# A change to a kernel

A Trainium2 kernel in raw Bass for eight cores. Each change is traced through the code before it is run; then its result is given, and at the end why.

## The inputs

From the reference program:

~~~python
D_MODEL = 1024
BATCH = 1
SEQ = 2048
DEPTH = 1
CHUNK = 64
HEAD_DIM = 64
ROPE_THETA = 10000.0
EPS = 1e-6
NEG_INF = -1e30
SWA_Q_HEADS = 8
SWA_KV_HEADS = 2
SWA_GROUP = SWA_Q_HEADS // SWA_KV_HEADS
SWA_WINDOW = 128
SWA_WINDOW_CHUNKS = SWA_WINDOW // CHUNK
SWA_Q_W = SWA_Q_HEADS * HEAD_DIM
SWA_KV_W = SWA_KV_HEADS * HEAD_DIM
SGU_GROUPS = 4
SGU_GROUP_WIDTH = 64
SGU_WIDTH = SGU_GROUPS * SGU_GROUP_WIDTH
SGU_BLOCK = 128
MEM_LEN = 256
MEM_HEADS = 4
MEM_WIDTH = MEM_HEADS * HEAD_DIM
N_BRANCHES = 3
D_FF = 4 * D_MODEL
IN_COLS = SWA_Q_W + 2 * SWA_KV_W + 2 * SGU_WIDTH + MEM_WIDTH
MIX_WIDTH = SWA_Q_W + SGU_WIDTH + MEM_WIDTH
IN_SPLITS = (SWA_Q_W, SWA_Q_W + SWA_KV_W, SWA_Q_W + 2 * SWA_KV_W,
             SWA_Q_W + 2 * SWA_KV_W + 2 * SGU_WIDTH)
kernel_name = 'hybrid_chunk_causal_gated_block'
_drawn_inputs = setup_inputs
def setup_inputs(seed: int = 0) -> dict:
    key = jax.random.key(seed)
    ks = jax.random.split(key, 24)
    f32 = jnp.float32
    nrm = lambda k, shp, scale: jax.random.normal(k, shp, f32) * scale
    gain = lambda k, shp: 1.0 + 0.02 * jax.random.normal(k, shp, f32)
    x = jax.random.normal(ks[0], (BATCH, SEQ, D_MODEL), f32)
    mem = jax.random.normal(ks[1], (BATCH, MEM_LEN, D_MODEL), f32)
    offset = jax.random.randint(ks[2], (BATCH,), 0, 65536, dtype=jnp.int32)
    positions = (offset[:, None] + jnp.arange(SEQ, dtype=jnp.int32)[None, :]).astype(jnp.int32)
    w_branch = jnp.concatenate([
        nrm(ks[13], (DEPTH, SWA_Q_W, D_MODEL), SWA_Q_W ** -0.5),
        nrm(ks[14], (DEPTH, SGU_WIDTH, D_MODEL), SGU_WIDTH ** -0.5),
        nrm(ks[15], (DEPTH, MEM_WIDTH, D_MODEL), MEM_WIDTH ** -0.5)], axis=1)
    return {
        'x': x,
        'mem': mem,
        'positions': positions,
        'attn_norm_g': gain(ks[3], (DEPTH, D_MODEL)),
        'w_in': nrm(ks[4], (DEPTH, D_MODEL, IN_COLS), D_MODEL ** -0.5),
        'swa_sinks': nrm(ks[5], (DEPTH, SWA_Q_HEADS), 1.0),
        'sgu_ln_g': gain(ks[6], (DEPTH, SGU_WIDTH)),
        'sgu_ln_b': nrm(ks[7], (DEPTH, SGU_WIDTH), 0.02),
        'sgu_w_s': nrm(ks[8], (DEPTH, SGU_GROUPS, SGU_BLOCK, SGU_BLOCK), SGU_BLOCK ** -0.5),
        'sgu_b_s': 1.0 + nrm(ks[9], (DEPTH, SGU_GROUPS, SGU_BLOCK), 0.1),
        'mem_norm_g': gain(ks[10], (DEPTH, D_MODEL)),
        'w_mem_kv': nrm(ks[11], (DEPTH, D_MODEL, 2 * MEM_WIDTH), D_MODEL ** -0.5),
        'w_gate': nrm(ks[12], (DEPTH, D_MODEL, N_BRANCHES * D_MODEL), D_MODEL ** -0.5),
        'b_gate': nrm(ks[16], (DEPTH, N_BRANCHES * D_MODEL), 0.02),
        'w_branch': w_branch,
        'w_out': nrm(ks[17], (DEPTH, D_MODEL, D_MODEL), D_MODEL ** -0.5),
        'ffn_norm_g': gain(ks[18], (DEPTH, D_MODEL)),
        'w_ff1': nrm(ks[19], (DEPTH, D_MODEL, D_FF), D_MODEL ** -0.5),
        'w_ff2': nrm(ks[20], (DEPTH, D_FF, D_MODEL), D_FF ** -0.5),
        'final_norm_g': gain(ks[21], (D_MODEL,)),
    }
def setup_inputs(seed=0):
    import zlib
    import numpy as np
    out = dict(_drawn_inputs(seed))
    spreads = {}
    factors = {'attn_norm_g': 4.737,
     'swa_sinks': 64.0,
     'sgu_ln_g': 22.508,
     'sgu_ln_b': 21.743,
     'mem_norm_g': 8.0,
     'b_gate': 8.0,
     'ffn_norm_g': 12.668,
     'final_norm_g': 7.593,
     'sgu_b_s': 3.725}
    for name, (base, spread) in spreads.items():
        noise = np.random.default_rng([zlib.crc32(name.encode()), seed]).standard_normal(out[name].shape)
        drawn = base * np.exp(spread * noise) if base else spread * noise
        out[name] = __import__('jax').numpy.asarray(drawn.astype(out[name].dtype))
    for name, factor in factors.items():
        out[name] = (out[name] * factor).astype(out[name].dtype)
    return out
~~~

## The kernel

This version passes the check below. Parts that the changes do not touch are left out, as marked.

~~~python
import concourse.bass as bass
from concourse import mybir
from contextlib import ExitStack
F32 = mybir.dt.float32
F32R = mybir.dt.float32r
I32 = mybir.dt.int32
ACT = mybir.ActivationFunctionType
ALU = mybir.AluOpType
AX = mybir.AxisListType
CORES = 8
P = 128
D = 1024
KC = D // P
SEQ = 2048
T = SEQ // CORES
CH = 64
HALO = CH
TH = HALO + T
NCH = T // CH
NT = T // P
MEM = 256
MT = MEM // P
EPS = 1e-6
SCALE = CH ** -0.5
GELU_C, GELU_S = 0.044715, 0.7978845608028654
MASKED = -1e31
WINDOWS = (0, HALO, TH - P)
FIRST, TOGETHER = 4, 4
PAIR = 2 * TH + 2 * TOGETHER * P
ATTEND = 0
Q_S, V_S, U_S, Z_S, QM_S = 4, 5, 6, 8, 10
PROJ, MEM_STRIPS, GATES, BRANCH, OUT, QUARTERS = 12, 4, 24, 8, 8, 4
# ... lines 33 to 37 left out
STRIPS = FF0 + QUARTERS * 2 * KC
HALVED = FIRST
RAW_SLOTS, W_SLOTS = 4, 4
WARM = 8
LO_AHEAD = W_SLOTS - 1
C_GATTN, C_GMEM, C_GFFN, C_GFIN = 0, 8, 16, 24
C_BGATE = 32
C_SINK = 56
C_INVF, C_SIGN, C_HALFPI, C_MASK = 60, 61, 62, 63
GAINS = 64
C_BS = GAINS
C_LNG = C_BS + 2 * P
C_LNB = C_LNG + 256
C_WS = C_LNB + 256
C_ALL = C_WS + 4 * P
ST_MAX, ST_NEGM, ST_SINKEXP, ST_SUM, ST_RDEN = 0, 4, 8, 12, 16
ST_BN, ST_LN, ST_LNRSTD = 20, 32, 36
ST_MS, ST_RSTD, ST_MEM_MS, ST_MEM_RSTD, ST_Y_MS, ST_Y_RSTD = 40, 44, 48, 50, 52, 54
ST_X1_SUM, ST_R2, ST_Y_SUM = 56, 58, 60
ST_QSCALE = 48 + 16
TWO_PI_PARTS = (6.28125, 0.00193023681640625, 5.062669515609741e-06, 7.6936233e-09)
ROUND = 12582912.0
def build(nc, xw, memT, early, weights, small, gfin, yT):
    ctx = ExitStack()
    with ctx:
        def sb(name, shape, dt=F32):
            return ctx.enter_context(nc.sbuf_tensor(name, shape, dt))
        def sem(name):
            return ctx.enter_context(nc.semaphore(name))
# ... lines 67 to 69 left out
        RAW = [sb(f"RAW{j}", [P, D]) for j in range(RAW_SLOTS)]
        W_hi = [sb(f"W_hi{j}", [P, D], F32R) for j in range(W_SLOTS)]
        W_lo = [sb(f"W_lo{j}", [P, D], F32R) for j in range(W_SLOTS)]
        XW = sb("XW", [P, GAINS + FIRST * PAIR])
        mem_x = sb("mem_x", [P, KC * MEM])
        G = sb("G", [P, GATES * T])
        C = sb("C", [P, C_ALL - GAINS])
        HB = sb("HB", [P, GATES])
        EARLY = sb("EARLY", [P, TH + P], I32)
# ... lines 79 to 85 left out
        KM, VM = sb("KM", [P, 2 * MEM]), sb("VM", [P, MT * 256])
        v_tok = sb("v_tok", [P, NCH * P])
        probsT, ff_rows = sb("probsT", [P, 1024]), sb("ff_rows", [P, 4 * T])
        st = sb("st", [P, 66])
        neg_sink = sb("neg_sink", [P, 4])
        mh, one = sb("mh", [P, 1]), sb("one", [P, 1])
        PS = ctx.enter_context(nc.psum_tensor("PS", [P, 8 * 512], F32))
        def bank(i, n=512, o=0):
            return PS[:, 512 * i + o:512 * i + o + n]
# ... lines 95 to 106 left out
        x2 = G[:, KC * T:2 * KC * T].rearrange("p (t c) -> p t c", t=NT)
        x1_tok = G[:, 2 * KC * T:3 * KC * T].rearrange("p (t c) -> p t c", t=NT)
        gain_row = mem_x[:, 0:D]
# ... lines 110 to 117 left out
        y_stored = [sem(f"y_stored{j}") for j in range(4)]
        gain_loaded = sem("gain_loaded")
        early_loaded, rest_loaded = (sem(n) for n in ("early_loaded", "rest_loaded"))
        names = """half_hi half_lo w_hi w_lo strip_done act_evicted dve_evicted setup hb_ready power_set warm_set
            x_hi h_ready x_squared x_sum x_stat x_ms x_rstd x_rows_ready x_spread x_rstd_ready
            mem_hi mem_ready mem_squared mem_sum mem_stat mem_ms mem_rstd mem_rows_ready mem_spread mem_rstd_ready
            angle_step angle trig rope_scaled q_scaled k_swapped k_step k_ready q_swapped q_step q_ready
            v_turned v_copied z_step z_y_ready z_tanh z_ready
            ln_stat ln_var ln_step ln_rstd ln_x ln_gx ln_ready sgu_mixed sgu_bias sgu_o sgu_hi sgu_ready
            scored masked row_max neg_max shifted exp_done den_done rden_done p_ready turned probsT_copied pv_done o_hi o_ready
            gate_ready term_ready merged_sum merged_hi merged_ready
            x1_ready hf_hi hf_ready x1_turned x1_copied x1_sum x1_ms r2_ready
            ff1_evicted hid_hi hid_sq hid_ready first_done x2_ready x2_sum x2_sums x2g_ready
            x2_ms y_rstd y_ready""".split()
        sig = {n: sem(n) for n in names}
        def place(h):
            return 2 * (h % 2) + h // 2
        def acc(half, t):
            return bank(4 + 2 * half + t)
        ff1_strip = lambda q, j: FF0 + q * 2 * KC + j
        ff2_strip = lambda q, m: FF0 + q * 2 * KC + KC + m
        hidden = lambda q: (M_hi, M_lo) if q % 2 == 0 else (O_hi, O_lo)
        def dve_evictions(s):
            return s - V_S + 1 - (MEM0 - QM_S if s >= MEM0 else 0)
        program = ctx.enter_context(nc.Block())
        @program.sync
        def _(sp):
            def load(s):
                if s >= FIRST + RAW_SLOTS:
                    sp.wait_ge(sig["w_lo"], s - RAW_SLOTS - FIRST + 1)
                sp.dma_start(RAW[s % RAW_SLOTS][:], weights[s - FIRST, :, :]).then_inc(raw_loaded[s % RAW_SLOTS], 16)
            half = KC * MEM // 2
            for j in range(FIRST):
                part = slice(GAINS + j * PAIR if j else 0, GAINS + (j + 1) * PAIR)
                sp.dma_start(XW[:, part], xw[:, part]).then_inc(first_loaded[j], 16)
            load(4)
            load(5)
            sp.dma_start(EARLY[:], early[:, :]).then_inc(early_loaded, 16)
            for s in range(6, 8):
                load(s)
            for j in range(2):
                part = slice(j * half, (j + 1) * half)
                sp.dma_start(mem_x[:, part], memT[:, part]).then_inc(mem_loaded[j], 16)
                load(8 + j)
            sp.dma_start(C[:], small[:, :]).then_inc(rest_loaded, 16)
            for s in range(10, FF0 + 4):
                load(s)
            sp.wait_ge(sig["turned"], NCH + NT)
            sp.dma_start(gain_row, gfin[0:1, :].partition_broadcast(P).squeeze(1)).then_inc(gain_loaded, 16)
            for s in range(FF0 + 4, STRIPS):
                load(s)
            for j in range(4):
                half, t = j % 2, j // 2
                sp.wait_ge(sig["y_ready"], j + 1)
                sp.dma_start(yT[:, 512 * j:512 * (j + 1)], x2[:, t, 512 * half:512 * (half + 1)]).then_inc(y_stored[j], 16)
            for j in range(4):
                sp.wait_ge(y_stored[j], 16)
        @program.tensor
        def _(pe):
            def product(s, k, out, hi, lo, start, stop, shared=False):
                w = slice(k * P, (k + 1) * P)
                wh, wl = W_hi[s % W_SLOTS][:, w], W_lo[s % W_SLOTS][:, w]
                pe.matmul(out, wh, hi, start=start, stop=False, skip_group_check=shared)
                pe.matmul(out, wh, lo, start=False, stop=False, skip_group_check=shared)
                return pe.matmul(out, wl, hi, start=False, stop=stop, skip_group_check=shared)
            def strip(s, out, src, pitch, first, width):
                pe.wait_ge(sig["w_lo"], s - HALVED + 1)
                for k in range(KC):
                    t = slice(k * pitch + first, k * pitch + first + width)
                    last = product(s, k, out, src[0][:, t], src[1][:, t], k == 0, k == KC - 1)
                last.then_inc(sig["strip_done"], 1)
            def bank_free(s):
                if s <= U_S:
                    pe.wait_ge(sig["act_evicted"], {V_S: 2, U_S: 1}[s])
                    return
                last = s - 4 if s - 2 in (Z_S, Z_S + 1, MEM0, MEM0 + 1) else s - 2
                if QM_S <= last < MEM0:
                    pe.wait_ge(sig["act_evicted"], last - QM_S + 6)
                else:
                    pe.wait_ge(sig["dve_evicted"], dve_evictions(last))
            def by_token(s, half, out, src, pitch, first, ready=None):
                pe.wait_ge(sig["w_lo"], s - HALVED + 1)
                for i in range(KC // 2):
# ... lines 201 to 213 left out
            def turn(out, in_):
                return pe.transpose(out, in_, ident)
            def spread(rows, out, starts, name):
                for j, t in enumerate(starts):
                    last = turn(out[:, t:t + P], rows[:, j * P:(j + 1) * P])
                last.then_inc(name, 1)
            def token_stat(src, out, starts, name):
                for j, t in enumerate(starts):
                    last = pe.matmul(out[:, j:j + 1], src[:, t:t + P], one[:], start=True, stop=True)
                last.then_inc(name, 1)
            H, O, M = (H_hi, H_lo), (O_hi, O_lo), (M_hi, M_lo)
# ... lines 225 to 238 left out
            def proj(s):
                if s >= V_S:
                    bank_free(s)
                at, width = (0, TH) if s == V_S else (HALO, T)
                strip(s, bank(4 if s == Q_S else s % 2, width), H, TH, at, width)
# ... lines 244 to 289 left out
            def swa_turn(n):
                pe.wait_ge(sig["p_ready"], (n + 1))
                for c in range(4):
                    last = turn(bank(4)[:, c * P:(c + 1) * P], probs[n % 2][:, c * P:(c + 1) * P])
                last.then_inc(sig["turned"], 1)
            def swa_pv(n):
                pe.wait_ge(sig["probsT_copied"], n + 1)
                if n == 0:
                    pe.wait_ge(sig["v_copied"], 1)
                pe.wait_ge(sig["o_ready"], n)
                for kv in range(2):
                    last = pe.matmul(bank(7)[CH * kv:CH * kv + CH, 0:256], v_tok[:, n * P + CH * kv:n * P + CH * kv + CH],
                                     probsT[:, 256 * kv:256 * kv + 256], start=True, stop=True)
                last.then_inc(sig["pv_done"], 1)
# ... lines 304 to 322 left out
            def mem_turn(t):
                pe.wait_ge(sig["p_ready"], (NCH + t + 1))
                for j in range(4 * MT):
                    last = turn(PS[:, 2048 + j * P:2048 + (j + 1) * P], probs[t % 2][:, j * P:(j + 1) * P])
                last.then_inc(sig["turned"], 1)
# ... lines 328 to 376 left out
            def strip_pair(s, outs, src, ready, late):
                for first, end in ((0, KC - late), (KC - late, KC)):
                    for j in range(2):
# ... lines 380 to 386 left out
                        if end == KC:
                            last.then_inc(sig["strip_done"], 1)
            pe.wait_ge(sig["dve_evicted"], dve_evictions(GATE0 + GATES - 1))
            strip_pair(OUT0, (bank(0, T), bank(1, T)), M, sig["merged_ready"], 2)
# ... lines 391 to 393 left out
            def ff1_bank(i):
                return bank((i + 2) % 3, T)
            def ff1(q):
                for j in range(KC):
                    i = q * KC + j
                    if i == 0:
                        pe.wait_ge(sig["x1_ready"], OUT - 1)
                        strip_pair(FF0, (ff1_bank(0), ff1_bank(1)), H, sig["hf_ready"], 1)
                    elif i >= 2:
                        if i == 2:
                            pe.wait_ge(sig["x1_ready"], OUT)
                        else:
                            pe.wait_ge(sig["ff1_evicted"], i - 2)
                        strip(ff1_strip(q, j), ff1_bank(i), H, T, 0, T)
                    if i == 3:
                        turn_x1()
            def turn_x1():
                for half in range(2):
                    for t in range(NT):
                        for j in range(4):
                            at = (4 * half + j) * T + t * P
                            last = turn(acc(half, t)[:, j * P:(j + 1) * P], x1[:, at:at + P])
                        last.then_inc(sig["x1_turned"], 1)
            def ff2(q):
                hi, lo = hidden(q)
                if q == 0:
                    pe.wait_ge(sig["x1_copied"], 4)
                for m in range(KC):
                    s, half, pair = ff2_strip(q, m), m // 4, m % 4
                    wh, wl = W_hi[s % W_SLOTS], W_lo[s % W_SLOTS]
                    pe.wait_ge(sig["w_lo"], s - HALVED + 1)
                    for t in range(NT):
                        for i in range(2):
                            k = 2 * pair + i
                            if half == 0 and t == 0:
                                pe.wait_ge(sig["hid_ready"], q * KC + k + 1)
                            tokens, cols = slice(k * T + t * P, k * T + (t + 1) * P), slice(512 * i, 512 * (i + 1))
                            begin, end = q == 0 and k == 0, q == QUARTERS - 1 and k == KC - 1
                            pe.matmul(acc(half, t), hi[:, tokens], wh[:, cols], start=begin, stop=False)
                            pe.matmul(acc(half, t), hi[:, tokens], wl[:, cols], start=False, stop=False)
                            last = pe.matmul(acc(half, t), lo[:, tokens], wh[:, cols], start=False, stop=end)
                        if t == 0 and q == QUARTERS - 1 and pair == 3:
                            last.then_inc(sig["first_done"], 1)
                    last.then_inc(sig["strip_done"], 1)
            for q in range(QUARTERS):
                ff1(q)
                ff2(q)
        @program.scalar
        def _(act):
            def split_hi(s):
                if s >= STRIPS:
                    return
                act.wait_ge(raw_loaded[s % RAW_SLOTS], 16 * (s // RAW_SLOTS))
                act.wait_ge(sig["strip_done"], s - W_SLOTS + 1)
                act.activation(W_hi[s % W_SLOTS][:], RAW[s % RAW_SLOTS][:], ACT.Copy).then_inc(sig["w_hi"], 1)
            def mean_square(src, c, n, name):
                act.activation(st[:, c:c + n], src, ACT.Copy, scale=1.0 / D, bias=EPS).then_inc(name, 1)
            def mem_hi(k):
                t = slice(k * MEM, (k + 1) * MEM)
                if k % 4 == 0:
                    act.wait_ge(mem_loaded[k // 4], 16)
                act.activation(M_hi[:, t], mem_x[:, t], ACT.Copy, scale=col(C_GMEM + k)).then_inc(sig["mem_hi"], 1)
            def x_hi(k):
                t = slice(k * TH, (k + 1) * TH)
                if k % 2 == 0:
                    act.wait_ge(first_loaded[k // 2], 16)
                act.activation(H_hi[:, t], x_at(k), ACT.Copy, scale=col(C_GATTN + k)).then_inc(sig["x_hi"], 1)
            def half_hi(k):
                j, part = k // 2, slice(k % 2 * TOGETHER * P, (k % 2 + 1) * TOGETHER * P)
                act.activation(W_hi[j][:, part], first_w(j)[:, part], ACT.Copy).then_inc(sig["half_hi"], 1)
            def evict(i):
                s = FIRST - 1 if i < TOGETHER else Q_S + i - TOGETHER
                act.wait_ge(sig["strip_done"], s + 1)
                dst = q_raw[:, i - 1, :] if i else k_raw[:]
                act.activation(dst, bank(i, T if i else TH), ACT.Copy).then_inc(sig["act_evicted"], 1)
            def evict_qm(j):
                act.wait_ge(sig["strip_done"], QM_S + j + 1)
                act.activation(qm[:, j * T:(j + 1) * T], bank((QM_S + j) % 2, T), ACT.Copy).then_inc(sig["act_evicted"], 1)
            def x_squares(j):
                t = slice(2 * j * TH, 2 * (j + 1) * TH)
                act.activation(x_sq[:, t], pairs[:, j, 0:2 * TH], ACT.Square).then_inc(sig["x_squared"], 1)
            def mem_squares(j):
                t = slice(2 * j * MEM, 2 * (j + 1) * MEM)
                if j % 2 == 0:
                    act.wait_ge(mem_loaded[j // 2], 16)
                act.activation(mem_sq[:, t], mem_x[:, t], ACT.Square).then_inc(sig["mem_squared"], 1)
# ... lines 480 to 532 left out
            def gelu_tanh():
                act.wait_ge(sig["z_y_ready"], 1)
                act.activation(z_y[:], z_y[:], ACT.Tanh, scale=GELU_S).then_inc(sig["z_tanh"], 1)
            def gate_slot(g):
                split_hi(GATE0 + g + W_SLOTS)
                act.wait_ge(sig["dve_evicted"], dve_evictions(GATE0 + g))
                act.activation(G3[:, g, :], gate_in[g % 2], ACT.Tanh, bias=HB[:, g:g + 1], scale=0.5)\
                    .then_inc(sig["gate_ready"], 1)
            def swa_exps(n):
                act.wait_ge(sig["neg_max"], n + 1)
                for c in range(4):
                    act.activation(probs[n % 2][:, c * P:(c + 1) * P], scores[:, c, 0:P], ACT.Exp, scale=SCALE,
                                   bias=st[:, ST_NEGM + c:ST_NEGM + c + 1],
                                   accum_out=st[:, ST_SUM + c:ST_SUM + c + 1]).then_inc(sig["exp_done"], 1)
                act.wait_ge(sig["shifted"], n + 1)
                act.activation(st[:, ST_SINKEXP:ST_SINKEXP + 4], st[:, ST_SINKEXP:ST_SINKEXP + 4], ACT.Exp)\
                    .then_inc(sig["exp_done"], 1)
            def mem_exps(t):
                act.wait_ge(sig["neg_max"], NCH + t + 1)
                for c in range(4):
                    act.activation(probs[t % 2][:, c * MEM:(c + 1) * MEM], scores[:, c, :], ACT.Exp,
                                   scale=st[:, ST_QSCALE + t:ST_QSCALE + t + 1],
                                   bias=st[:, ST_NEGM + c:ST_NEGM + c + 1],
                                   accum_out=st[:, ST_SUM + c:ST_SUM + c + 1]).then_inc(sig["exp_done"], 1)
            def turned_copy(i, width):
                act.wait_ge(sig["turned"], i + 1)
                act.activation(probsT[:, 0:width], PS[:, 2048:2048 + width], ACT.Copy).then_inc(sig["probsT_copied"], 1)
            def head_major(tile, k0, n, t0, width):
                return tile[:].rearrange("p (k t) -> p k t", t=T)[:, k0:k0 + n, t0:t0 + width]
            def swa_o(n):
                act.wait_ge(sig["pv_done"], n + 1)
                act.activation(head_major(O_hi, 0, 4, n * CH, CH), bank(7, 256).rearrange("p (s c) -> p s c", c=CH),
                               ACT.Copy).then_inc(sig["o_hi"], 1)
            def mem_o(t):
                act.wait_ge(sig["pv_done"], NCH + t + 1)
                act.activation(head_major(O_hi, 6, 2, t * P, P), bank(7, 256).rearrange("p (s c) -> p s c", c=P),
                               ACT.Copy).then_inc(sig["o_hi"], 1)
            def sgu_o():
                act.wait_ge(sig["sgu_o"], 1)
                act.activation(O_hi[:, 4 * T:6 * T].rearrange("p (j t) -> p j t", t=T), mixed, ACT.Copy).then_inc(sig["sgu_hi"], 1)
            def square_x2(half):
                for t in range(NT):
                    i, c = 2 * half + t, ST_Y_SUM + 2 * t + half
                    act.wait_ge(sig["x2_ready"], i + 1)
                    if half == 0:
                        act.wait_ge(sig["x1_sum"], NT)
                    else:
                        act.wait_ge(sig["x2_sum"], i - 1)
                    act.activation(ff_rows[:, 512 * t:512 * (t + 1)], x2[:, t, 512 * half:512 * (half + 1)], ACT.Square,
                                   accum_out=st[:, c:c + 1]).then_inc(sig["x2_sum"], 1)
            for g in range(GATES):
                if g == ATTEND:
                    swa_exps(0)
                gate_slot(g)
                for n in range(NCH):
                    if g == 3 * n + 2 + ATTEND:
# ... lines 589 to 608 left out
            for m in range(OUT):
                t = slice(m * T, (m + 1) * T)
                act.wait_ge(sig["x1_ready"], m + 1)
                act.activation(H_hi[:, t], x1[:, t], ACT.Copy, scale=col(C_GFFN + m)).then_inc(sig["hf_hi"], 1)
                split_hi(OUT0 + m + W_SLOTS)
            def ff1(q):
                hi = hidden(q)[0]
                for j in range(KC):
                    i = q * KC + j
                    act.wait_ge(sig["strip_done"], ff1_strip(q, j) + 1)
                    if i >= 2:
                        act.wait_ge(sig["hid_sq"], i - 1)
                    act.activation(relu[i % 2], bank((i + 2) % 3, T), ACT.Relu).then_inc(sig["ff1_evicted"], 1)
                    act.wait_ge(sig["ff1_evicted"], i + 1)
                    act.activation(hi[:, j * T:(j + 1) * T], relu[i % 2], ACT.Square).then_inc(sig["hid_hi"], 1)
                    split_hi(ff1_strip(q, j) + W_SLOTS)
                    if i in (4, 5):
                        for t in range(NT):
                            half = i - 4
                            act.wait_ge(sig["x1_turned"], 2 * half + t + 1)
                            act.activation(x1_tok[:, t, 512 * half:512 * (half + 1)], acc(half, t), ACT.Copy)\
                                .then_inc(sig["x1_copied"], 1)
                    if i in (6, 7):
                        t = i - 6
                        act.wait_ge(sig["x1_copied"], 4)
                        if t == 1:
                            act.wait_ge(sig["x1_sum"], 1)
                        act.activation(ff_rows[:], x1_tok[:, t, :], ACT.Square,
                                       accum_out=st[:, ST_X1_SUM + t:ST_X1_SUM + t + 1]).then_inc(sig["x1_sum"], 1)
            for q in range(QUARTERS):
                ff1(q)
                for m in range(KC):
                    split_hi(ff2_strip(q, m) + W_SLOTS)
                    if q == QUARTERS - 1 and m == 5:
                        square_x2(0)
            square_x2(1)
        @program.vector
        def _(dve):
            def split_lo(s):
                if s >= STRIPS:
                    return
                dve.wait_ge(sig["w_hi"], s - HALVED + 1)
                hi, lo, raw = W_hi[s % W_SLOTS], W_lo[s % W_SLOTS], RAW[s % RAW_SLOTS][:]
                dve.tensor_tensor(lo[:], raw, f32(hi[:]), ALU.subtract).then_inc(sig["w_lo"], 1)
            def rows_of(dst, c, n, ready, name):
                dve.wait_ge(ready, 1)
                dve.tensor_copy(dst[:, 0:n * P].rearrange("p (t c) -> p t c", c=P),
                                st[:, c:c + n].unsqueeze(2).to_broadcast([P, n, P])).then_inc(name, 1)
            def mem_low(k):
                t = slice(k * MEM, (k + 1) * MEM)
                dve.wait_ge(sig["mem_hi"], k + 1)
                dve.scalar_tensor_tensor(M_lo[:, t], mem_x[:, t], col(C_GMEM + k), f32(M_hi[:, t]), ALU.mult, ALU.subtract)\
                    .then_inc(sig["mem_ready"], 1)
            def x_low(k):
                t = slice(k * TH, (k + 1) * TH)
                dve.wait_ge(sig["x_hi"], k + 1)
                dve.scalar_tensor_tensor(H_lo[:, t], x_at(k), col(C_GATTN + k), f32(H_hi[:, t]), ALU.mult, ALU.subtract)\
                    .then_inc(sig["h_ready"], 1)
            def half_lo(k):
                j, part = k // 2, slice(k % 2 * TOGETHER * P, (k % 2 + 1) * TOGETHER * P)
                dve.wait_ge(sig["half_hi"], k + 1)
                dve.tensor_tensor(W_lo[j][:, part], first_w(j)[:, part], f32(W_hi[j][:, part]), ALU.subtract)\
                    .then_inc(sig["half_lo"], 1)
# ... lines 672 to 675 left out
            def fold(tile, width, i, squared, name):
                dve.wait_ge(squared, 4)
                n = width >> (i + 1)
                if i:
                    dve.wait_ge(name, i)
                dve.tensor_tensor(tile[:, 0:n], tile[:, 0:n], tile[:, n:2 * n], ALU.add).then_inc(name, 1)
# ... lines 682 to 687 left out
            def evict(s, dst, src, scale):
                dve.wait_ge(sig["strip_done"], s + 1)
                dve.tensor_tensor(dst, src, scale, ALU.mult).then_inc(sig["dve_evicted"], 1)
# ... lines 691 to 709 left out
            def scale_angles():
                dve.wait_ge(sig["trig"], 3)
                dve.tensor_tensor(SIN[:], SIN[:], x_rstd_bc[:], ALU.mult).then_inc(sig["rope_scaled"], 1)
                dve.tensor_tensor(COS[:], COS[:], x_rstd_bc[:], ALU.mult).then_inc(sig["rope_scaled"], 1)
            def turn_keys():
                dve.wait_ge(sig["k_swapped"], 4 * 16)
                dve.wait_ge(sig["rope_scaled"], 2)
                dve.tensor_tensor(k_rot[:], k_rot[:], SIN[:], ALU.mult).then_inc(sig["k_step"], 1)
                dve.tensor_tensor(k_raw[:], k_raw[:], COS[:], ALU.mult).then_inc(sig["k_step"], 1)
                dve.wait_ge(sig["k_step"], 2)
                dve.tensor_tensor(k_rot[:], k_rot[:], k_raw[:], ALU.add).then_inc(sig["k_ready"], 1)
# ... lines 721 to 730 left out
            def gelu_argument():
                dve.wait_ge(sig["dve_evicted"], QM_S - V_S)
                dve.scalar_tensor_tensor(z_y[:], z_raw[:], GELU_C, z_raw[:], ALU.mult, ALU.mult).then_inc(sig["z_step"], 1)
            def gelu_argument_rest():
                dve.wait_ge(sig["z_step"], 1)
                dve.scalar_tensor_tensor(z_y[:], z_y[:], 1.0, z_raw[:], ALU.add, ALU.mult).then_inc(sig["z_y_ready"], 1)
            def gelu_twice():
                dve.wait_ge(sig["z_tanh"], 1)
                dve.scalar_tensor_tensor(z_g[:], z_y[:], 1.0, z_raw[:], ALU.add, ALU.mult).then_inc(sig["z_ready"], 1)
# ... lines 740 to 747 left out
            def evict_tokens(s, dst, src, c):
                dve.wait_ge(sig["strip_done"], s + 2)
                for t in range(2):
                    cols = slice(256 * t, 256 * (t + 1))
                    dve.tensor_scalar(dst[:, cols], src[:, cols], st[:, c + t:c + t + 1], None, ALU.mult)\
                        .then_inc(sig["dve_evicted"], 1)
# ... lines 754 to 789 left out
            def gate_slot(g):
                if g >= 2:
                    dve.wait_ge(sig["gate_ready"], g - 1)
                evict(GATE0 + g, gate_in[g % 2], bank((GATE0 + g) % 2, T), own)
# ... lines 794 to 807 left out
            def mem_head(t):
                i = NCH + t
                dve.wait_ge(sig["scored"], i + 1)
                dve.tensor_reduce(st[:, ST_MAX:ST_MAX + 4], scores, AX.X, ALU.max).then_inc(sig["row_max"], 1)
                dve.wait_ge(sig["row_max"], i + 1)
                dve.wait_ge(sig["q_scaled"], 1)
                dve.tensor_scalar(st[:, ST_NEGM:ST_NEGM + 4], st[:, ST_MAX:ST_MAX + 4], st[:, ST_QSCALE + t:ST_QSCALE + t + 1],
                                  -1.0, ALU.mult, ALU.mult).then_inc(sig["neg_max"], 1)
            def normalise(i, width):
                p3 = probs[i % 2][:, 0:4 * width].rearrange("p (c k) -> p c k", k=width)
                dve.reciprocal(st[:, ST_RDEN:ST_RDEN + 4], st[:, ST_SUM:ST_SUM + 4]).then_inc(sig["rden_done"], 1)
                dve.wait_ge(sig["rden_done"], i + 1)
                dve.tensor_tensor(p3, p3, st[:, ST_RDEN:ST_RDEN + 4].unsqueeze(2).to_broadcast([P, 4, width]), ALU.mult)\
                    .then_inc(sig["p_ready"], 1)
            def swa_tail(n):
                dve.wait_ge(sig["exp_done"], 5 * (n + 1))
                dve.tensor_tensor(st[:, ST_SUM:ST_SUM + 4], st[:, ST_SUM:ST_SUM + 4],
                                  st[:, ST_SINKEXP:ST_SINKEXP + 4], ALU.add).then_inc(sig["den_done"], 1)
                dve.wait_ge(sig["den_done"], n + 1)
                normalise(n, P)
            def mem_tail(t):
                dve.wait_ge(sig["exp_done"], 5 * NCH + 4 * (t + 1))
                normalise(NCH + t, MEM)
            def low(k0, n, t0, width, i):
                view = lambda tile: tile[:].rearrange("p (k t) -> p k t", t=T)[:, k0:k0 + n, t0:t0 + width]
                dve.wait_ge(sig["o_hi"], i + 1)
                dve.tensor_tensor(view(O_lo), bank(7, 256).rearrange("p (s c) -> p s c", c=width), f32(view(O_hi)),
                                  ALU.subtract).then_inc(sig["o_ready"], 1)
            def layer_norm():
                dve.wait_ge(sig["z_ready"], 1)
                for t in range(NT):
                    bn, mv = slice(ST_BN + 6 * t, ST_BN + 6 * t + 6), slice(ST_LN + 2 * t, ST_LN + 2 * t + 2)
                    dve.bn_stats(st[:, bn], z_g[:, 256 * (NT + t):256 * (NT + t + 1)]).then_inc(sig["ln_stat"], 1)
                    dve.wait_ge(sig["ln_stat"], t + 1)
                    dve.bn_aggr(st[:, mv], st[:, bn]).then_inc(sig["ln_var"], 1)
# ... lines 843 to 862 left out
            def sgu_low():
                dve.wait_ge(sig["sgu_hi"], 1)
                dve.wait_ge(sig["sgu_o"], 1)
                own = lambda tile: tile[:, 4 * T:6 * T].rearrange("p (j t) -> p j t", t=T)
                dve.tensor_tensor(own(O_lo), mixed, f32(own(O_hi)), ALU.subtract)\
                    .then_inc(sig["sgu_ready"], 1)
# ... lines 869 to 914 left out
            def merged_low(m):
                t = slice(m * T, (m + 1) * T)
                dve.wait_ge(sig["merged_hi"], m + 1)
                dve.scalar_tensor_tensor(M_lo[:, t], term[m % 2][:, 0:T], 0.5, f32(M_hi[:, t]), ALU.mult, ALU.subtract)\
                    .then_inc(sig["merged_ready"], 1)
# ... lines 920 to 926 left out
            for m in range(OUT):
                t = slice(m * T, (m + 1) * T)
                dve.wait_ge(sig["strip_done"], OUT0 + m + 1)
                dve.tensor_tensor(x1[:, t], bank(m % 2, T), x_at(m, HALO), ALU.add).then_inc(sig["x1_ready"], 1)
                dve.wait_ge(sig["x1_ready"], m + 1)
                if m < OUT - 1:
# ... lines 933 to 938 left out
            def ff1(q):
                hi, lo = hidden(q)
                for j in range(KC):
                    i, t = q * KC + j, slice(j * T, (j + 1) * T)
                    dve.wait_ge(sig["ff1_evicted"], i + 1)
                    dve.tensor_tensor(hid[i % 2], relu[i % 2], relu[i % 2], ALU.mult).then_inc(sig["hid_sq"], 1)
                    dve.wait_ge(sig["hid_sq"], i + 1)
                    dve.wait_ge(sig["hid_hi"], i + 1)
                    dve.tensor_tensor(lo[:, t], hid[i % 2], f32(hi[:, t]), ALU.subtract).then_inc(sig["hid_ready"], 1)
                    split_lo(ff1_strip(q, j) + LO_AHEAD)
            def x2_of(half):
                for t in range(NT):
                    cols = slice(512 * half, 512 * (half + 1))
                    if t == 0:
                        dve.wait_ge(sig["first_done"], half + 1)
                    else:
                        dve.wait_ge(sig["strip_done"], ff2_strip(QUARTERS - 1, 4 * half + 3) + 1)
                    dve.scalar_tensor_tensor(x2[:, t, cols], acc(half, t), st[:, ST_R2 + t:ST_R2 + t + 1], x1_tok[:, t, cols],
                                             ALU.mult, ALU.add).then_inc(sig["x2_ready"], 1)
            for q in range(QUARTERS):
                ff1(q)
                if q == 0:
                    dve.wait_ge(sig["x1_sum"], NT)
                    dve.tensor_scalar(st[:, ST_R2:ST_R2 + NT], st[:, ST_X1_SUM:ST_X1_SUM + NT], 1.0 / D, EPS, ALU.mult, ALU.add)\
                        .then_inc(sig["x1_ms"], 1)
                    dve.wait_ge(sig["x1_ms"], 1)
                    dve.reciprocal(st[:, ST_R2:ST_R2 + NT], st[:, ST_R2:ST_R2 + NT]).then_inc(sig["r2_ready"], 1)
                for m in range(KC):
                    split_lo(ff2_strip(q, m) + LO_AHEAD)
                    if q == QUARTERS - 1 and m == 4:
                        dve.wait_ge(sig["r2_ready"], 1)
                        x2_of(0)
            x2_of(1)
            dve.wait_ge(gain_loaded, 16)
            for t in range(NT):
                dve.wait_ge(sig["x2_ready"], 3 + t)
                dve.wait_ge(sig["x2_sum"], 3 + t)
                dve.tensor_tensor(x2[:, t, :], x2[:, t, :], gain_row, ALU.mult).then_inc(sig["x2g_ready"], 1)
                if t == 0:
                    continue
                sums = st[:, ST_Y_SUM:ST_Y_SUM + 2 * NT].rearrange("p (t j) -> p t j", j=2)
                dve.tensor_tensor(st[:, ST_Y_MS:ST_Y_MS + NT], sums[:, :, 0], sums[:, :, 1], ALU.add).then_inc(sig["x2_sums"], 1)
            dve.wait_ge(sig["x2_sums"], 1)
            dve.tensor_scalar(st[:, ST_Y_MS:ST_Y_MS + NT], st[:, ST_Y_MS:ST_Y_MS + NT], 1.0 / D, EPS, ALU.mult, ALU.add)\
                .then_inc(sig["x2_ms"], 1)
            dve.wait_ge(sig["y_rstd"], 1)
            for j in range(4):
                half, t = j % 2, j // 2
                cols = slice(512 * half, 512 * (half + 1))
                dve.wait_ge(sig["x2g_ready"], t + 1)
                dve.tensor_scalar(x2[:, t, cols], x2[:, t, cols], st[:, ST_Y_RSTD + t:ST_Y_RSTD + t + 1], None, ALU.mult)\
                    .then_inc(sig["y_ready"], 1)
        @program.gpsimd
        def _(pool):
            def power(out, in_, width, name):
                return pool.tensor_tensor(out, in_, mh[:].to_broadcast([P, width]), ALU.pow).then_inc(name, 1)
            pool.memset(warm, 1.0).then_inc(sig["warm_set"], 1)
            pool.memset(mh[:], -0.5).then_inc(sig["power_set"], 1)
            pool.memset(one[:], 1.0).then_inc(sig["power_set"], 1)
            pool.wait_ge(sig["power_set"], 2)
            def swap_halves(dst, src, name):
                for j in range(4):
                    o = 32 * (j ^ 1)
                    pool.dma_start(dst[32 * j:32 * j + 32], src[o:o + 32]).then_inc(name, 16)
            pool.wait_ge(sig["act_evicted"], 1)
            swap_halves(k_rot, k_raw, sig["k_swapped"])
            pool.wait_ge(sig["x_ms"], 1)
            power(st[:, ST_RSTD:ST_RSTD + 3], st[:, ST_MS:ST_MS + 3], 3, sig["x_rstd"])
            pool.wait_ge(sig["act_evicted"], 5)
            swap_halves(q_rot, q_raw, sig["q_swapped"])
            pool.wait_ge(sig["mem_ms"], 1)
            power(st[:, ST_MEM_RSTD:ST_MEM_RSTD + MT], st[:, ST_MEM_MS:ST_MEM_MS + MT], MT, sig["mem_rstd"])
            for t in range(NT):
                c, v = ST_LNRSTD + t, ST_LN + 2 * t + 1
                pool.wait_ge(sig["ln_var"], t + 1)
                pool.tensor_scalar(st[:, c:c + 1], st[:, v:v + 1], 4.0 * EPS, None, ALU.add).then_inc(sig["ln_step"], 1)
                pool.wait_ge(sig["ln_step"], t + 1)
                power(st[:, c:c + 1], st[:, c:c + 1], 1, sig["ln_rstd"])
            for m in range(BRANCH):
                t3 = term[m % 2]
                pool.wait_ge(sig["term_ready"], m + 1)
                pool.tensor_tensor(t3[:, 0:T], t3[:, 0:T], t3[:, T:2 * T], ALU.add).then_inc(sig["merged_sum"], 1)
                pool.wait_ge(sig["merged_sum"], 2 * m + 1)
                pool.tensor_tensor(t3[:, 0:T], t3[:, 0:T], t3[:, 2 * T:3 * T], ALU.add).then_inc(sig["merged_sum"], 1)
            pool.wait_ge(sig["x2_ms"], 1)
            power(st[:, ST_Y_RSTD:ST_Y_RSTD + NT], st[:, ST_Y_MS:ST_Y_MS + NT], NT, sig["y_rstd"])
def layout(x, mem, positions, attn_norm_g, w_in, swa_sinks, sgu_ln_g, sgu_ln_b, sgu_w_s, sgu_b_s, mem_norm_g,
           w_mem_kv, w_gate, b_gate, w_branch, w_out, ffn_norm_g, w_ff1, w_ff2, final_norm_g):
    import numpy as np
    def feature_major(a):
        n = a.shape[0]
        return np.ascontiguousarray(a.reshape(n, KC, P).transpose(2, 1, 0)).reshape(P, KC * n)
    def strips(w):
        n = w.shape[1] // P
        return w.reshape(KC, P, n, P).transpose(2, 1, 0, 3).reshape(n, P, D)
    def blocks(w):
        return w.reshape(4, 2, P, 2, 512).transpose(3, 0, 2, 1, 4).reshape(8, P, D)
    def halves(w):
        return w.reshape(2, KC // 2, P, 256).transpose(0, 2, 1, 3).reshape(2, P, D)
    q_cols = np.concatenate([np.arange(CH) + CH * h for j in range(4) for h in (j, j + 4)])
    cols = np.concatenate([np.arange(512, 640), q_cols, np.arange(640, 1536)])
    rows = np.concatenate([q_cols, np.arange(512, D)])
    ff = []
    for q in range(QUARTERS):
        ff += [strips(w_ff1[0][:, q * D:(q + 1) * D]), blocks(w_ff2[0][q * D:(q + 1) * D])]
    w_in = w_in[0][:, cols]
    z, qm = 8 * P, 10 * P
    heads = strips(w_in[:, :z])
    first = heads[:TOGETHER].reshape(TOGETHER, P, FIRST, 2, P).transpose(2, 1, 3, 0, 4).reshape(FIRST, P, 2 * TOGETHER * P)
    weights = np.concatenate([heads[TOGETHER:], halves(w_in[:, z:qm]), strips(w_in[:, qm:]),
                              halves(w_mem_kv[0][:, 256:]), strips(w_mem_kv[0][:, :256]),
                              strips(w_gate[0]), strips(w_branch[0][rows]), strips(w_out[0])] + ff)
    chunked = lambda v: v.reshape(-1, P).T
    half = CH // 2
    freq = (10000.0 ** (-np.arange(half) / half)).astype(np.float32)
    sinks = np.repeat(swa_sinks[0].reshape(4, 2).T, CH, axis=0)
    b_s = np.repeat(sgu_b_s[0].reshape(2, 2, P).transpose(1, 0, 2).reshape(2, 2 * P), CH, axis=0)
    row = lambda v: np.broadcast_to(v.reshape(1, -1), (P, v.size))
    padded = np.concatenate([np.zeros((HALO, D), x.dtype), x[0]])
    positions = np.concatenate([np.zeros((1, HALO), positions.dtype), positions], axis=1)
    unit = np.eye(P, dtype=np.float32).view(np.int32)
    maps = []
    for c in range(CORES):
        fixed = np.zeros((P, 4), np.float32)
        fixed[:, 0] = np.tile(freq, 4)
        fixed[:, 1] = np.tile(np.repeat(np.array([-1, 1], np.float32), half), 2)
        fixed[:, 2] = np.pi / 2
        fixed[:, 3] = MASKED if c == 0 else 0.0
        small = np.concatenate([
            chunked(attn_norm_g[0]), chunked(mem_norm_g[0]), chunked(ffn_norm_g[0]), chunked(final_norm_g),
            chunked(b_gate[0]), sinks, fixed, b_s,
            row(sgu_ln_g[0]), row(sgu_ln_b[0]), sgu_w_s[0].transpose(2, 0, 1).reshape(P, 4 * P)], axis=1)
        gains, small = small[:, :GAINS], small[:, GAINS:]
        here = slice(c * T, c * T + TH)
        x_pairs = feature_major(padded[here]).reshape(P, FIRST, 2 * TH)
        xw = np.concatenate([gains, np.concatenate([x_pairs, first.transpose(1, 0, 2)], axis=2).reshape(P, FIRST * PAIR)], axis=1)
        maps.append({"xw": xw, "memT": feature_major(mem[0]),
                     "early": np.concatenate([np.broadcast_to(positions[:, here], (P, TH)), unit], axis=1), "weights": weights,
                     "small": np.ascontiguousarray(small), "gfin": np.ascontiguousarray(final_norm_g.reshape(1, D))})
    return maps
def kernel(**inputs):
# ... lines 1080 to 1084 left out
    aps = {n: nc.dram_tensor(n, a.shape, mybir.dt.from_np(a.dtype), kind="ExternalInput").ap() for n, a in maps[0].items()}
    yT = nc.dram_tensor("yT", (P, KC * T), F32, kind="ExternalOutput").ap()
    build(nc, yT=yT, **aps)
# ... lines 1088 to 1091 left out
~~~

## The check

Each version is built for the chip and then run in the instruction-level simulator with its race detector on. The run must end, and the outputs must be finite and agree with the reference within bounds. A version can fail by a data race, a semaphore race, a deadlock, NaN or inf, wrong values, a read of memory that it has not written, or a refusal by the build. The simulator fills memory that was never written with NaN and refuses most reads of bytes that still belong to an earlier tile.

## Change 1, to the kernel above

~~~diff
--- before.py
+++ after.py
@@ -127,7 +127,7 @@
             scored masked row_max neg_max shifted exp_done den_done rden_done p_ready turned probsT_copied pv_done o_hi o_ready
             gate_ready term_ready merged_sum merged_hi merged_ready
             x1_ready hf_hi hf_ready x1_turned x1_copied x1_sum x1_ms r2_ready
-            ff1_evicted hid_hi hid_sq hid_ready first_done x2_ready x2_sum x2_sums x2g_ready
+            ff1_evicted hid_hi hid_sq hid_ready first_done x2_ready x2_sum x2_sums x2g_ready y_scaled
             x2_ms y_rstd y_ready""".split()
         sig = {n: sem(n) for n in names}
         def place(h):
@@ -139,6 +139,7 @@
         hidden = lambda q: (M_hi, M_lo) if q % 2 == 0 else (O_hi, O_lo)
         def dve_evictions(s):
             return s - V_S + 1 - (MEM0 - QM_S if s >= MEM0 else 0)
+        y_part = lambda j: x2[:, j // 2, 512 * (j % 2):512 * (j % 2 + 1)]
         program = ctx.enter_context(nc.Block())
         @program.sync
         def _(sp):
@@ -166,10 +167,9 @@
             sp.dma_start(gain_row, gfin[0:1, :].partition_broadcast(P).squeeze(1)).then_inc(gain_loaded, 16)
             for s in range(FF0 + 4, STRIPS):
                 load(s)
-            for j in range(4):
-                half, t = j % 2, j // 2
-                sp.wait_ge(sig["y_ready"], j + 1)
-                sp.dma_start(yT[:, 512 * j:512 * (j + 1)], x2[:, t, 512 * half:512 * (half + 1)]).then_inc(y_stored[j], 16)
+            for j in (0, 1, 3):
+                sp.wait_ge(sig["y_ready"], min(j, 2) + 1)
+                sp.dma_start(yT[:, 512 * j:512 * (j + 1)], y_part(j)).then_inc(y_stored[j], 16)
             for j in range(4):
                 sp.wait_ge(y_stored[j], 16)
         @program.tensor
@@ -418,23 +418,30 @@
                 hi, lo = hidden(q)
                 if q == 0:
                     pe.wait_ge(sig["x1_copied"], 4)
-                for m in range(KC):
+                def part(m, t):
                     s, half, pair = ff2_strip(q, m), m // 4, m % 4
                     wh, wl = W_hi[s % W_SLOTS], W_lo[s % W_SLOTS]
                     pe.wait_ge(sig["w_lo"], s - HALVED + 1)
+                    for i in range(2):
+                        k = 2 * pair + i
+                        if half == 0 and t == 0:
+                            pe.wait_ge(sig["hid_ready"], q * KC + k + 1)
+                        tokens, cols = slice(k * T + t * P, k * T + (t + 1) * P), slice(512 * i, 512 * (i + 1))
+                        begin, end = q == 0 and k == 0, q == QUARTERS - 1 and k == KC - 1
+                        pe.matmul(acc(half, t), hi[:, tokens], wh[:, cols], start=begin, stop=False)
+                        pe.matmul(acc(half, t), hi[:, tokens], wl[:, cols], start=False, stop=False)
+                        last = pe.matmul(acc(half, t), lo[:, tokens], wh[:, cols], start=False, stop=end)
+                    if t == 0 and q == QUARTERS - 1 and pair == 3:
+                        last.then_inc(sig["first_done"], 1)
+                    if t == 1:
+                        last.then_inc(sig["strip_done"], 1)
+                together = 4 if q == QUARTERS - 1 else KC
+                for m in range(together):
                     for t in range(NT):
-                        for i in range(2):
-                            k = 2 * pair + i
-                            if half == 0 and t == 0:
-                                pe.wait_ge(sig["hid_ready"], q * KC + k + 1)
-                            tokens, cols = slice(k * T + t * P, k * T + (t + 1) * P), slice(512 * i, 512 * (i + 1))
-                            begin, end = q == 0 and k == 0, q == QUARTERS - 1 and k == KC - 1
-                            pe.matmul(acc(half, t), hi[:, tokens], wh[:, cols], start=begin, stop=False)
-                            pe.matmul(acc(half, t), hi[:, tokens], wl[:, cols], start=False, stop=False)
-                            last = pe.matmul(acc(half, t), lo[:, tokens], wh[:, cols], start=False, stop=end)
-                        if t == 0 and q == QUARTERS - 1 and pair == 3:
-                            last.then_inc(sig["first_done"], 1)
-                    last.then_inc(sig["strip_done"], 1)
+                        part(m, t)
+                for t in range(NT):
+                    for m in range(together, KC):
+                        part(m, t)
             for q in range(QUARTERS):
                 ff1(q)
                 ff2(q)
@@ -579,7 +586,7 @@
                     else:
                         act.wait_ge(sig["x2_sum"], i - 1)
                     act.activation(ff_rows[:, 512 * t:512 * (t + 1)], x2[:, t, 512 * half:512 * (half + 1)], ACT.Square,
-                                   accum_out=st[:, c:c + 1]).then_inc(sig["x2_sum"], 1)
+                                   scale=1.0 / 32, accum_out=st[:, c:c + 1]).then_inc(sig["x2_sum"], 1)
             for g in range(GATES):
                 if g == ATTEND:
                     swa_exps(0)
@@ -642,6 +649,11 @@
                     if q == QUARTERS - 1 and m == 5:
                         square_x2(0)
             square_x2(1)
+            act.wait_ge(sig["x2g_ready"], 1)
+            act.wait_ge(sig["y_rstd"], 2)
+            act.activation(y_part(2), y_part(2), ACT.Copy, scale=st[:, ST_Y_RSTD + 1:ST_Y_RSTD + 2]).then_inc(sig["y_scaled"], 1)
+            act.wait_ge(sig["y_scaled"], 1)
+            act.dma_start(yT[:, 2 * 512:3 * 512], y_part(2)).then_inc(y_stored[2], 16)
         @program.vector
         def _(dve):
             def split_lo(s):
@@ -946,15 +958,14 @@
                     dve.wait_ge(sig["hid_hi"], i + 1)
                     dve.tensor_tensor(lo[:, t], hid[i % 2], f32(hi[:, t]), ALU.subtract).then_inc(sig["hid_ready"], 1)
                     split_lo(ff1_strip(q, j) + LO_AHEAD)
-            def x2_of(half):
-                for t in range(NT):
-                    cols = slice(512 * half, 512 * (half + 1))
-                    if t == 0:
-                        dve.wait_ge(sig["first_done"], half + 1)
-                    else:
-                        dve.wait_ge(sig["strip_done"], ff2_strip(QUARTERS - 1, 4 * half + 3) + 1)
-                    dve.scalar_tensor_tensor(x2[:, t, cols], acc(half, t), st[:, ST_R2 + t:ST_R2 + t + 1], x1_tok[:, t, cols],
-                                             ALU.mult, ALU.add).then_inc(sig["x2_ready"], 1)
+            def x2_of(half, t):
+                cols = slice(512 * half, 512 * (half + 1))
+                if t == 0:
+                    dve.wait_ge(sig["first_done"], half + 1)
+                else:
+                    dve.wait_ge(sig["strip_done"], ff2_strip(QUARTERS - 1, 4 * half + 3) + 1)
+                dve.scalar_tensor_tensor(x2[:, t, cols], acc(half, t), st[:, ST_R2 + t:ST_R2 + t + 1], x1_tok[:, t, cols],
+                                         ALU.mult, ALU.add).then_inc(sig["x2_ready"], 1)
             for q in range(QUARTERS):
                 ff1(q)
                 if q == 0:
@@ -967,27 +978,30 @@
                     split_lo(ff2_strip(q, m) + LO_AHEAD)
                     if q == QUARTERS - 1 and m == 4:
                         dve.wait_ge(sig["r2_ready"], 1)
-                        x2_of(0)
-            x2_of(1)
+                        for t in range(NT):
+                            x2_of(0, t)
+            sums = st[:, ST_Y_SUM:ST_Y_SUM + 2 * NT].rearrange("p (t j) -> p t j", j=2)
+            def mean_of(t):
+                c = ST_Y_MS + t
+                dve.wait_ge(sig["x2_ms"], 1)
+                dve.wait_ge(sig["x2_sum"], NT + t + 1)
+                dve.tensor_tensor(st[:, c:c + 1], st[:, c:c + 1], sums[:, t, 1:2], ALU.add).then_inc(sig["x2_sums"], 1)
+            def y_of(j):
+                c = ST_Y_RSTD + j // 2
+                dve.wait_ge(sig["y_rstd"], j // 2 + 1)
+                dve.scalar_tensor_tensor(y_part(j), y_part(j), st[:, c:c + 1], gain_row[:, 512 * (j % 2):512 * (j % 2 + 1)],
+                                         ALU.mult, ALU.mult).then_inc(sig["y_ready"], 1)
+            dve.wait_ge(sig["x2_sum"], NT)
+            dve.tensor_scalar(st[:, ST_Y_MS:ST_Y_MS + NT], sums[:, :, 0], EPS, None, ALU.add).then_inc(sig["x2_ms"], 1)
             dve.wait_ge(gain_loaded, 16)
-            for t in range(NT):
-                dve.wait_ge(sig["x2_ready"], 3 + t)
-                dve.wait_ge(sig["x2_sum"], 3 + t)
-                dve.tensor_tensor(x2[:, t, :], x2[:, t, :], gain_row, ALU.mult).then_inc(sig["x2g_ready"], 1)
-                if t == 0:
-                    continue
-                sums = st[:, ST_Y_SUM:ST_Y_SUM + 2 * NT].rearrange("p (t j) -> p t j", j=2)
-                dve.tensor_tensor(st[:, ST_Y_MS:ST_Y_MS + NT], sums[:, :, 0], sums[:, :, 1], ALU.add).then_inc(sig["x2_sums"], 1)
-            dve.wait_ge(sig["x2_sums"], 1)
-            dve.tensor_scalar(st[:, ST_Y_MS:ST_Y_MS + NT], st[:, ST_Y_MS:ST_Y_MS + NT], 1.0 / D, EPS, ALU.mult, ALU.add)\
-                .then_inc(sig["x2_ms"], 1)
-            dve.wait_ge(sig["y_rstd"], 1)
-            for j in range(4):
-                half, t = j % 2, j // 2
-                cols = slice(512 * half, 512 * (half + 1))
-                dve.wait_ge(sig["x2g_ready"], t + 1)
-                dve.tensor_scalar(x2[:, t, cols], x2[:, t, cols], st[:, ST_Y_RSTD + t:ST_Y_RSTD + t + 1], None, ALU.mult)\
-                    .then_inc(sig["y_ready"], 1)
+            dve.tensor_tensor(y_part(2), y_part(2), gain_row[:, 0:512], ALU.mult).then_inc(sig["x2g_ready"], 1)
+            x2_of(1, 0)
+            mean_of(0)
+            for j in range(2):
+                y_of(j)
+            x2_of(1, 1)
+            mean_of(1)
+            y_of(3)
         @program.gpsimd
         def _(pool):
             def power(out, in_, width, name):
@@ -1020,8 +1034,9 @@
                 pool.tensor_tensor(t3[:, 0:T], t3[:, 0:T], t3[:, T:2 * T], ALU.add).then_inc(sig["merged_sum"], 1)
                 pool.wait_ge(sig["merged_sum"], 2 * m + 1)
                 pool.tensor_tensor(t3[:, 0:T], t3[:, 0:T], t3[:, 2 * T:3 * T], ALU.add).then_inc(sig["merged_sum"], 1)
-            pool.wait_ge(sig["x2_ms"], 1)
-            power(st[:, ST_Y_RSTD:ST_Y_RSTD + NT], st[:, ST_Y_MS:ST_Y_MS + NT], NT, sig["y_rstd"])
+            for t in range(NT):
+                pool.wait_ge(sig["x2_sums"], t + 1)
+                power(st[:, ST_Y_RSTD + t:ST_Y_RSTD + t + 1], st[:, ST_Y_MS + t:ST_Y_MS + t + 1], 1, sig["y_rstd"])
 def layout(x, mem, positions, attn_norm_g, w_in, swa_sinks, sgu_ln_g, sgu_ln_b, sgu_w_s, sgu_b_s, mem_norm_g,
            w_mem_kv, w_gate, b_gate, w_branch, w_out, ffn_norm_g, w_ff1, w_ff2, final_norm_g):
     import numpy as np
~~~

### Trace

1. The hunks in order, with no judgement.
- `names` gains `y_scaled`; `y_part(j)` is a view of `x2`.
- The sync engine stores parts 0, 1 and 3, waiting on `y_ready`.
- `ff2` becomes `part(m, t)`. In the last quarter, strips 4 to 7 run first for t=0, then for t=1. Banks 4 to 7, `w_lo`, `strip_done` and `first_done` are touched.
- `square_x2` gets `scale=1.0 / 32`.
- The scalar engine scales part 2 in place and stores it (`y_rstd`, `x2g_ready`, `y_scaled`, `y_stored[2]`).
- `x2_of(half, t)` handles one block. The vector tail is rebuilt around `mean_of` and `y_of`, with st columns 52 to 55 and 60 to 63.
- GpSimd raises the power one column at a time.

2. Views. For j=0..3, `y_part(j)` is `x2[:, 0, 0:512]`, `x2[:, 0, 512:1024]`, `x2[:, 1, 0:512]`, `x2[:, 1, 512:1024]`. The old store had `half, t = j % 2, j // 2`, the same blocks with the same `yT` columns 512*j. The stores cover all four j: three on sync, and j=2 as `yT[:, 2 * 512:3 * 512]` on the scalar engine.

3. Does the last quarter need more weight slots than exist? Name the strips F0..F7 for `ff2_strip(3, m)`. For t=0, F4, F5, F6 and F7 are all read before any of them is released, since `strip_done` rises only under `if t == 1`. That is four strips in `W_SLOTS` = 4. `split_hi` of F7 waits `strip_done >= s - W_SLOTS + 1`, which is F3 + 1. F3 finishes in the first loop, with both t. F4 needs F0, F5 needs F1, F6 needs F2. No wait needs a strip of the late group. `load(F7)` needs `w_lo` for F3 only.

4. Can the vector or scalar order still cause a cycle? Scalar calls `split_hi(F7)` at m=3 and reaches `square_x2(0)` at m=5. Vector calls `split_lo(F4 + 3)` = F7 at m=4, before `x2_of(0, 0)`. Thus every low part exists before vector waits for `first_done` 1 or F3 + 1. The tensor engine can run through F7 without anything from the new tail. Vector's m=5..7 calls return at `s >= STRIPS`. A deadlock here is excluded.

5. Counts from the tensor engine. `first_done` rises at (m=3, t=0) to 1 and at (m=7, t=0) to 2. `strip_done` rises once per m, on t=1: after F3, F3 + 1; then F4..F7 in order, ending at F7 + 1. `x2_of(1, 0)` waits `first_done` 2 and reads `acc(1, 0)`, bank 6. What does the tensor engine write at that time? The t=1 loop writes `acc(1, 1)`, bank 7. `x2_of(0, t)` reads banks 4 and 5 while banks 6 and 7 are written. `x2_of(1, 1)` reads bank 7 after F7 + 1. The Trainium skill's PSUM page makes the hazard bank by quadrant, and the banks differ throughout. Its TensorE page says matmuls finish in program order, so the increment on the last one covers its predecessors.

6. Accumulation. Each acc bank gets start only at q=0, k=0 (per half and t), and `end` at q=3, k=7 for each t. Within a bank the order of m is still 4, 5, 6, 7. Regrouping by t leaves each bank's own sequence unchanged. `hid_ready` waits sit on half 0, t=0; by half 1 all eight were awaited.

7. Mean square arithmetic. `Square` with scale 1/32 gives x²/1024 = x²/D. Columns are `ST_Y_SUM + 2t + half`: 60, 61 for t=0 and 62, 63 for t=1. The vector engine waits `x2_sum` 2, that is both half-0 squares, then writes 52 and 53 as columns 60 and 62 plus EPS. `mean_of(0)` adds column 61 after `x2_sum` 3; `mean_of(1)` adds 63 after 4. The result is mean + EPS, with the old `1.0 / D` multiply dropped exactly once. The x1 statistic is separate and keeps its own `1.0 / D`.

8. Same-engine read after write on vector: are the removed `x2_ready` waits needed? The vector page warns that the DRAIN after every DVE op does not protect such reads.
- Part 2: written by `x2_of(0, 1)`, which raises `x2_ready` to 2. The scalar square waits for 2 and raises `x2_sum` to 2; vector waits for that. Both the write and the scalar read are behind it.
- `y_of(1)`: `x2_of(1, 0)` raises `x2_ready` to 3, the square raises `x2_sum` to 3, and `mean_of(0)` waited for it.
- `y_of(3)`: the same chain through 4.
- `y_of(0)`: `x2_sum` 2 already covers it.
- Columns 52 and 53: `mean_of` waits `x2_ms` 1.

9. Power chain. `mean_of(0)` makes `x2_sums` 1, GpSimd reads column 52 and writes 54, and `y_rstd` is 1. `y_of(0)` and `y_of(1)` wait for 1. `mean_of(1)` then writes 53, makes 2, GpSimd writes 55, and `y_rstd` is 2, awaited by `y_of(3)` and by scalar. Each count has one increasing engine, and the second increment cannot precede the first, because `mean_of(1)` stands behind `y_rstd` 1.

10. Part 2 on scalar. It waits `x2g_ready` 1 (the gain multiply) and `y_rstd` 2, then `ACT.Copy` with a [P,1] fp32 scale at column 55. The DMA waits `y_scaled` 1. No other engine touches part 2 after the gain: vector's later writes are parts 0, 1 and 3. The scalar engine may issue a plain DMA. Could the scalar queue stall the squares? `square_x2(1)` precedes these waits, so `x2_sum` 3 and 4 arrive first.

11. Sync counts. `y_ready` is raised by `y_of` 0, 1, 3 in that order. Waits for j=0, 1, 3 are 1, 2, 3, since `min(3, 2) + 1` = 3. `y_stored[2]` gets its 16 from the scalar DMA, so the final loop ends.

12. Legality and scratch. `scalar_tensor_tensor` takes SBUF x2, a [P,1] scalar and `gain_row` halves, all starting at partition 0; `gain_loaded` was awaited before. `sums[:, t, 1:2]` is [P,1], matching its output. `ff_rows` halves are reused in half 1 after `x2_sum` 1 and 2. One more semaphore adds little to roughly 120 of 256 on the core, of which some are reserved; the lines with the remaining declarations are left out.

13. Weighing. The riskiest new access is the vector read of bank 6 while tensor still accumulates t=1; `dve.wait_ge(sig["first_done"], half + 1)` and the separate bank 7 close it. The riskiest wait, four weight strips held at once, is met by four slots with F7 depending only on F3. Nothing found points to a failure, so the forecast is a pass.

Verdict before the run: it passes the check (chance of passing: 93 in 100).

### Result

The version passed the check. It also gave the right result on a Trainium2 chip.

## Why change 1 passed

A near version deadlocked:

~~~text
DeadlockException: Deadlock detected!
simulate(): machine quiescent with 9 timeline(s) still parked — deadlock:
  Core 0: DVE is stuck at I-4812 (TensorScalarPtr, kernel.py:987): y_rstd (Sem214) is 0 and must be >= 1. Nothing found on this core adds to it.
  Core 0: ACT is stuck at I-4011 (EventSemaphore, just before kernel.py:588): x2_ready (Sem209) is 3 and must be >= 4. DVE I-4816 (TensorScalarPtr, kernel.py:967) would add 1, but comes 2 instructions after I-4812, where DVE is stuck.
[cut]
~~~

From that version to this one:

~~~diff
--- before.py
+++ after.py
@@ -128,5 +128,5 @@
             gate_ready term_ready merged_sum merged_hi merged_ready
             x1_ready hf_hi hf_ready x1_turned x1_copied x1_sum x1_ms r2_ready
-            ff1_evicted hid_hi hid_sq hid_ready first_done x2_ready x2_sum x2g_ready y_scaled
+            ff1_evicted hid_hi hid_sq hid_ready first_done x2_ready x2_sum x2_sums x2g_ready y_scaled
             x2_ms y_rstd y_ready""".split()
         sig = {n: sem(n) for n in names}
@@ -982,4 +982,9 @@
                             x2_of(0, t)
             sums = st[:, ST_Y_SUM:ST_Y_SUM + 2 * NT].rearrange("p (t j) -> p t j", j=2)
+            def mean_of(t):
+                c = ST_Y_MS + t
+                dve.wait_ge(sig["x2_ms"], 1)
+                dve.wait_ge(sig["x2_sum"], NT + t + 1)
+                dve.tensor_tensor(st[:, c:c + 1], st[:, c:c + 1], sums[:, t, 1:2], ALU.add).then_inc(sig["x2_sums"], 1)
             def y_of(j):
                 c = ST_Y_RSTD + j // 2
@@ -992,7 +997,9 @@
             dve.tensor_tensor(y_part(2), y_part(2), gain_row[:, 0:512], ALU.mult).then_inc(sig["x2g_ready"], 1)
             x2_of(1, 0)
+            mean_of(0)
             for j in range(2):
                 y_of(j)
             x2_of(1, 1)
+            mean_of(1)
             y_of(3)
         @program.gpsimd
@@ -1028,4 +1035,7 @@
                 pool.wait_ge(sig["merged_sum"], 2 * m + 1)
                 pool.tensor_tensor(t3[:, 0:T], t3[:, 0:T], t3[:, 2 * T:3 * T], ALU.add).then_inc(sig["merged_sum"], 1)
+            for t in range(NT):
+                pool.wait_ge(sig["x2_sums"], t + 1)
+                power(st[:, ST_Y_RSTD + t:ST_Y_RSTD + t + 1], st[:, ST_Y_MS + t:ST_Y_MS + t + 1], 1, sig["y_rstd"])
 def layout(x, mem, positions, attn_norm_g, w_in, swa_sinks, sgu_ln_g, sgu_ln_b, sgu_w_s, sgu_b_s, mem_norm_g,
            w_mem_kv, w_gate, b_gate, w_branch, w_out, ffn_norm_g, w_ff1, w_ff2, final_norm_g):
~~~

The most breakable place is the new tail cycle. Vector must issue `mean_of(0)` before `y_of(0)`, because `y_of(0)` waits for `y_rstd` 1. The closing chain is in the code: `x2_of(1, 0)` raises `x2_ready` to 3, the third square raises `x2_sum` to 3, `mean_of(0)` raises `x2_sums` to 1, and GpSimd's `pool.wait_ge(sig["x2_sums"], t + 1)` lets `power` raise `y_rstd` to 1. None of these needs `x2_of(1, 1)`. That instruction then gives 4, 4, 2 and 2 along the same chain.

The near version lacks the GpSimd `power` loop, `mean_of` and both its calls. Its message names this exactly: DVE I-4812 waits for `y_rstd`, which is 0, and nothing found on the core adds to it. ACT waits for `x2_ready` 4, while DVE I-4816, which would add it, comes 2 instructions after I-4812. In the printed order I-4812 is `y_of(0)`, the first wait for `y_rstd`; `y_of(1)` is the next instruction and `x2_of(1, 1)` the second, I-4816. The rule is the code's own: a wait for a count of 1 or more is met only by an increment that someone issues.

The other risk is holding four weight strips until the t=1 pass. Their low parts need nothing later than the release of the fourth strip of that group of eight, and there are four slots. Bank 6 is read while bank 7 is written, which the Trainium skill's PSUM page allows.

The trace in hindsight. Step 9 decided it, by following `x2_sums` to `y_rstd` and back to vector, with step 10 placing both squares ahead of the scalar wait. Steps 3 to 5 closed the reordering in `ff2`. The semaphore total in step 12, "roughly 120 of 256", partly rests on left-out declarations; 107 are printed in `names`, `y_stored` and the three load semaphores. The simulator pass settles that the build accepts the operands and that no race, deadlock or value error was found there. The separate chip run settles that the result was right on a Trainium2 chip.

To carry over. When a tail statistic is split into per-token steps, follow each token's semaphore chain across the engines and confirm that every awaited count has an issued increment whose own needs all stand before the wait on its engine.
